# Transformer block with sparse and sliding-window attention and gated feed-forward

A Trainium2 kernel in raw Bass, and a series of changes to it. Each change is traced through the code, then its result is given.

The attention phase walks 56 items, 8 of kind "c" that cover a pair of heads and 48 of kinds "s", "w" and "b" that cover one head each. For a head item the Tensor engine puts scores in `banks[0]` to `banks[3]`, VectorE adds a table and takes the row minimum into `prob[n % 3]` and `stats`, ScalarE takes the exponential, and `normalise` scales the blocks while Pool scales the last one. The Tensor engine then transposes the blocks into the upper banks, ScalarE copies them to `pT` or `pT_b`, and `products` accumulates the output in `banks[7]`, which `out_hi` and `out_lo` split into `act_hi` and `act_lo`. Each engine has its own queue, and semaphore counts taken from tables such as `NORM_BEFORE`, `COPY_BEFORE` and `PV_BEFORE` order one stage behind another. Projections run before this phase; the output matmuls start in its last trips, and the feed-forward ones follow.

## The inputs

The reference program's inputs, by name, type and shape:

~~~text
x: float32 [1, 512, 2048]
rel_bias: float32 [32, 32]
norm_mix: float32 [1, 2048]
norm_ffn: float32 [1, 2048]
w_in: float32 [1, 2048, 3888]
b_in: float32 [1, 3888]
cmp_pos_k: float32 [1, 32, 64]
cmp_pos_v: float32 [1, 32, 64]
cmp_k_w1: float32 [1, 2048, 256]
cmp_k_w2: float32 [1, 256, 64]
cmp_v_w1: float32 [1, 2048, 256]
cmp_v_w2: float32 [1, 256, 64]
sinks: float32 [1, 16]
w_out: float32 [1, 2048, 2048]
w_gate: float32 [1, 2048, 5632]
w_up: float32 [1, 2048, 5632]
w_down: float32 [1, 5632, 2048]
norm_final: float32 [2048]
~~~

## The kernel

This version passes the check below. Parts that the changes do not touch are left out, as marked.

~~~python
import math
from contextlib import ExitStack
import numpy as np
import concourse.bass as bass
from concourse import mybir
F32 = mybir.dt.float32
F32R = mybir.dt.float32r
ALU = mybir.AluOpType
ACT = mybir.ActivationFunctionType
AX = mybir.AxisListType
P = 128
SEQ = 512
D_MODEL = 2048
HEAD_DIM = 64
NSA_HEADS = 16
NSA_KV = 4
SWA_HEADS = 16
HEADS = NSA_HEADS + SWA_HEADS
CMP_LEN = 32
CMP_STRIDE = 16
CMP_HIDDEN = 4 * HEAD_DIM
SWA_WINDOW = 128
NUM_BUCKETS = 32
REL_MAX_DISTANCE = 1024
D_FF = 5632
RMS_EPS = 1e-5
MASKED = 1e30
SCALE = HEAD_DIM ** -0.5
KT = D_MODEL // P
TT = SEQ // P
N_CMP = (SEQ - CMP_LEN) // CMP_STRIDE + 1
UNIT_KT = 4
UNIT_COLS = 512
UNIT = UNIT_KT * UNIT_COLS
RAW = 4
RING = 2
FF_BLOCKS = D_FF // UNIT_COLS
Q_A, Q_B, K_S, V_S, K_W, V_W, K_B, V_B, K_C, V_C, GATE = 0, 8, 16, 18, 20, 22, 24, 25, 26, 28, 30
PROJ_TILES = 31
N_GATES = 3 * NSA_HEADS
IN_RUNS = [(1024, 512, K_C), (1536, 512, K_S), (2048, 512, K_W), (2560, P, GATE), (3632, 256, K_B),
           (0, 512, Q_A), (512, 512, Q_A + 4), (2608, 512, Q_B), (3120, 512, Q_B + 4)]
NSA_COLS = P * TT * (TT + 1) // 2
def bucket_of_distance():
    exact = NUM_BUCKETS // 2
    d = np.arange(SEQ)
    ratio = np.log(np.maximum(d, 1).astype(np.float32) / np.float32(exact)) / np.float32(
        math.log(REL_MAX_DISTANCE / exact))
    large = exact + (ratio * np.float32(NUM_BUCKETS - exact)).astype(np.int32)
    return np.where(d < exact, d, np.minimum(large, NUM_BUCKETS - 1))
def in_units():
    units = []
    for g, (c0, n, tile) in enumerate(IN_RUNS):
        kt = UNIT // n
        units += [(g, k, kt, c0, n, tile) for k in range(0, KT, kt)]
    return units
IN_UNITS = in_units()
N_IN = len(IN_UNITS)
OUT0 = N_IN
N_OUT = 4 * (D_MODEL // UNIT_COLS)
FF0 = OUT0 + N_OUT
LOOP0 = FF0 + 8
PER_BLOCK = 12
LOOPS = FF_BLOCKS - 2
TAIL0 = LOOP0 + PER_BLOCK * LOOPS
IN_GROUPS = len(IN_RUNS)
IN_LAST = [max(n for n, u in enumerate(IN_UNITS) if u[0] == g) for g in range(IN_GROUPS)]
IN_TILES = [n // P for _, n, _ in IN_RUNS]
OUT_GROUP0 = IN_GROUPS + 1
FF_GROUP0 = OUT_GROUP0 + 4
LOOP_GROUP0 = FF_GROUP0 + 2
GROUPS_PER_BLOCK = 6
TAIL_GROUP0 = LOOP_GROUP0 + GROUPS_PER_BLOCK * LOOPS
def tiles_before(group):
    return sum(IN_TILES[:group]) + 4 * max(0, group - OUT_GROUP0)
ITEMS = []
for _pair in range(NSA_HEADS // 2):
    ITEMS += [("c", 2 * _pair)] + [(_b, 2 * _pair + _o) for _b in "sw" for _o in (0, 1)]
for _h in range(NSA_HEADS, HEADS):
    ITEMS += [("b", _h)]
N_ITEMS = len(ITEMS)
ROUNDS = HEADS // 4
def counts(per_item):
    total = [0]
    for item in ITEMS:
        total.append(total[-1] + per_item(item))
    return total
EXP_BEFORE = counts(lambda it: {"c": 1, "b": 5}.get(it[0], 4))
NORM_BEFORE = counts(lambda it: 1 if it[0] == "c" else 3)
COPY_BEFORE = counts(lambda it: {"c": 1, "b": 2}.get(it[0], 3))
HEAD_INDEX = counts(lambda it: it[0] != "c")
PV_RUNS = [x for x, (kind, h) in enumerate(ITEMS) if kind == "c" or h % 2]
PV_BEFORE = counts(lambda it: 1 if it[0] == "c" or it[1] % 2 else 0)
OUT_AFTER = [x for x, (kind, h) in enumerate(ITEMS) if kind in "wb" and h % 2]
def first_item(round_):
    return next(x for x, (_, h) in enumerate(ITEMS) if h // 4 == round_)
def last_item(head):
    return max(x for x, (kind, h) in enumerate(ITEMS) if h == head or (kind == "c" and h == head))
def key_columns(kind, i):
    if kind == "b":
        return (0, [0]) if i == 0 else (P + 2 * P * (i - 1), [i - 1, i])
    return P * i * (i + 1) // 2, list(range(i + 1))
T_BANK = {"n": [(0, 0), (1, 0), (2, 0), (1, 384)], "b": [(0, 0), (0, 256), (1, 0), (1, 256)]}
T_SBUF = {"n": [0, 512, 1024, 896], "b": [0, 256, 512, 768]}
T_COPIES = {"n": [(0, 0, 512), (1, 512, 512), (2, 1024, 256)], "b": [(0, 0, 512), (1, 512, 384)]}
ITEM_OF = [x for x, (kind, _) in enumerate(ITEMS) if kind != "c"]
STACK_BEFORE = [0]
for _r in range(ROUNDS):
    STACK_BEFORE.append(STACK_BEFORE[-1] + (8 if 4 * _r < NSA_HEADS else 6))
PREP_AFTER = {6: ["hidden0"], 9: ["hidden1"], 10: ["hidT0"], 16: ["hidT1", "kc", "gates"],
              17: ["vc"], 20: ["v0", "v1", "v2", "v3"], 24: ["v4"]}
PREP = {name: n + 1 for n, name in enumerate(sum(PREP_AFTER.values(), []))}
BIAS_W = SEQ + P
def build(nc, x, rel_bias, norm_mix, norm_ffn, w_in, b_in, cmp_pos_k, cmp_pos_v, cmp_k_w1,
# ... lines 115 to 117 left out
    xT_dram = nc.dram_tensor("xT_scratch", [KT, P, SEQ], F32).ap()
    bias_dram = nc.dram_tensor("bias_scratch", [HEADS, P, BIAS_W], F32)
    with ExitStack() as ctx:
        def sb(name, shape, dt=F32):
            return ctx.enter_context(nc.sbuf_tensor(name, shape, dt))
        def sem(name):
            return ctx.enter_context(nc.semaphore(name))
# ... lines 125 to 143 left out
        with nc.sbuf_tensor("proj_kv", [P, PROJ_TILES - K_S, SEQ], F32) as proj_kv:
# ... lines 145 to 149 left out
        banks = [ctx.enter_context(nc.psum_tensor(f"bank{i}", [P, SEQ], F32)) for i in range(8)]
        SETS = [banks[0:4], banks[4:8]]
        def tile_of(t):
            return proj_q[:, t, :] if t < K_S else proj_kv[:, t - K_S, :]
# ... lines 154 to 168 left out
        ROWS_C = NSA_KV * N_CMP
# ... lines 170 to 231 left out
        kc_made = sem("kc_made")
        prep_done = sem("prep_done")
        table_in = [sem(f"table_in{s}") for s in range(4)]
        stack_hi = sem("stack_hi")
        stack_lo = sem("stack_lo")
        scored = sem("scored")
        masked = sem("masked")
        exped = sem("exped")
        normed = sem("normed")
        factor_made = sem("factor_made")
        last_normed = sem("last_normed")
        transposed = sem("transposed")
        copied = sem("copied")
        pv_done = sem("pv_done")
        o_hi = sem("o_hi")
        o_lo = sem("o_lo")
        y_in = sem("y_in")
        gate_silu = sem("gate_silu")
        gate_ready = sem("gate_ready")
        ff_staged = sem("ff_staged")
# ... lines 252 to 261 left out
        ALL_READ = tiles_before(IN_GROUPS)
        SPLIT_AT = first_item(ROUNDS - 1) + 1
        RESIDUAL_ORDER = [(k, (ff_hi, ff_lo)) for k in range(4)] + [
            (k % KT, (act_hi, act_lo)) for k in range(4, KT + 4)]
        CONSTS = 14
        COPIES = 8
        BIAS_SAVED = 16 * 2 * (P // COPIES)
        FIRST_B = next(x for x, (kind, _) in enumerate(ITEMS) if kind == "b")
        C_LAST = max(x for x, (kind, _) in enumerate(ITEMS) if kind == "c")
        OUT_READ = tiles_before(FF_GROUP0)
        V_TILES = [(0, V_S, banks[4]), (1, V_S + 1, banks[5]), (2, V_W, banks[6]),
# ... lines 273 to 295 left out
        READ_TAIL = OUT_READ + 4 + 20 * LOOPS
        READ_PER_BLOCK = 4 * 5
        def unit_at(step):
            if step < N_IN:
                return IN_UNITS[step][2], IN_UNITS[step][4]
            return UNIT_KT, UNIT_COLS
        def raw_unit(slot, kt=UNIT_KT, cols=UNIT_COLS):
            return raw[:, slot, :].rearrange("p (t c) -> p t c", t=kt)
        def rows(w, r0, kt, c0, cols):
            return w[bass.ds(r0, kt * P), bass.ds(c0, cols)].rearrange("(t p) c -> p t c", p=P)
        block = ctx.enter_context(nc.Block())
        @block.sync
        def _(sp):
            def load(src, step, i=0, per=0, kt=UNIT_KT):
                slot = step % RAW
                if step >= RAW:
                    sp.wait_ge(lo_done, step - RAW + 1 + per * i)
                sp.dma_start(raw_unit(slot, kt), src).then_inc(raw_in[slot], 16)
            def load_in(step):
                _, k, kt, c0, n, _ = IN_UNITS[step]
                load(rows(w_in, P * k, kt, c0, n), step, kt=kt)
            def load_x(c):
                if c >= 2:
                    sp.wait_ge(xT_ready, 4 * (c - 1))
                sp.dma_start(x_chunk[c % 2], x[:, UNIT_COLS * c:UNIT_COLS * (c + 1)].rearrange(
                    "(i p) c -> p i c", p=P)).then_inc(x_in[c % 2], 16)
# ... lines 322 to 356 left out
            def load_out(n):
                load(rows(w_out, UNIT_COLS * (n % 4), UNIT_KT, UNIT_COLS * (n // 4), UNIT_COLS),
                     OUT0 + n)
            def load_table(h):
                if h >= 4:
                    sp.wait_ge(masked, 4 * (last_item(h - 4) + 1))
                if h == NSA_HEADS:
                    sp.wait_ge(pv_done, PV_BEFORE[C_LAST] + 1)
                first = 0 if h < NSA_HEADS else 2 * P
                sp.dma_start((tables if h < NSA_HEADS else tables_b)[:, h % 4, :],
                             bass.AP(bias_dram, h * P * BIAS_W + P - 1 + first,
                                     [[BIAS_W - 1, P], [1, SEQ - first]])).then_inc(table_in[h % 4], 16)
            sp.wait_ge(bias_saved, BIAS_SAVED)
            for h in range(HEADS):
                load_table(h)
                if h == NSA_HEADS + 3:
                    sp.wait_ge(pv_done, PV_BEFORE[FIRST_B])
                    load_out(0)
                    load_out(1)
                if h == HEADS - 4:
# ... lines 377 to 379 left out
                    sp.dma_start(yT[:, :, :], xT_dram.rearrange("k p c -> p k c"))\
                      .then_inc(y_in, 16)
            sp.wait_ge(pv_done, len(PV_RUNS))
            for n in range(2, N_OUT):
                load_out(n)
# ... lines 385 to 410 left out
            sp.wait_ge(out_saved, 16 * TT)
        @block.gpsimd
        def _(pool):
            nc.gpsimd.memset(ident[:, :], 0.0).then_inc(setup_pool, 1)
            nc.gpsimd.memset(valid[:, :], 1.0).then_inc(setup_pool, 1)
            pool.wait_ge(setup_pool, 2)
            nc.gpsimd.affine_select(out=ident[:, :], in_=ident[:, :], compare_op=ALU.not_equal,
                                    fill=1.0, base=0, pattern=[[-1, P]], channel_multiplier=1)\
              .then_inc(ident_made, 1)
            nc.gpsimd.affine_select(out=valid[:, :], in_=valid[:, :], compare_op=ALU.is_ge,
                                    fill=0.0, base=-(CMP_LEN - 1), pattern=[[0, 1]],
                                    channel_multiplier=1).then_inc(valid_made, 1)
            for k in range(KT):
                pool.wait_ge(x_staged, k + 1)
                if k >= 2:
                    pool.wait_ge(square_added, k - 1)
                nc.gpsimd.tensor_tensor(square[k % 2], x_stage[k % 2], x_stage[k % 2], ALU.mult)\
                  .then_inc(squared, 1)
            for x in ITEM_OF:
                n = HEAD_INDEX[x]
                off, keys = key_columns(ITEMS[x][0], TT - 1)
                p = prob[n % 3][:, off:off + P * len(keys)]
                pool.wait_ge(factor_made, n + 1)
                nc.gpsimd.tensor_scalar(p, p, stats[:, n % 4, 2, TT - 1:TT], None, ALU.mult)\
                  .then_inc(last_normed, 1)
            def scale_gate(base, i=0):
                for t in range(4):
                    pool.wait_ge(gate_silu, base + t + 1 + i * 4)
                    nc.gpsimd.tensor_tensor(ff_gate[:, t, :], ff_gate[:, t, :], rstd, ALU.mult)\
                      .then_inc(gate_ready, 1)
            scale_gate(0)
            with pool.Fori(0, LOOPS) as i:
                scale_gate(4, i)
            scale_gate(4 * (FF_BLOCKS - 1))
        @block.scalar
        def _(act):
            def split_hi(step, i=0, per=0):
                kt, cols = unit_at(step)
                act.wait_ge(raw_in[step % RAW], 16 * (step // RAW + 1) + 16 * (per // RAW) * i)
                if step >= RING:
                    act.wait_ge(unit_done, step - RING + 1 + per * i)
                nc.scalar.activation(w_hi[:, step % RING, 0:kt * cols],
                                     raw[:, step % RAW, 0:kt * cols], ACT.Copy)\
                  .then_inc(hi_done, 1)
            def input_tiles(c):
# ... lines 456 to 473 left out
            def root(n):
                act.wait_ge(mean_ready, n)
                nc.scalar.activation(square[0], sumsq, ACT.Sqrt).then_inc(root_ready, 1)
            def add_bias(g):
                for t in range(IN_TILES[g]):
                    n = tiles_before(g) + t + 1
                    act.wait_ge(bank_read, n)
                    p = tile_of(IN_RUNS[g][2] + t)
                    nc.scalar.activation(p, p, ACT.Identity,
                                         bias=b_tile[:, IN_RUNS[g][2] + t:IN_RUNS[g][2] + t + 1])\
                      .then_inc(biased, 1)
            def stack_hi_of(r):
                if r >= 2:
                    act.wait_ge(scored, 4 * first_item(r - 1))
                for src, dst, scale in stack_sources(r)[0]:
                    nc.scalar.activation(dst, src, ACT.Copy, scale=scale).then_inc(stack_hi, 1)
            act.dma_start(vec_rows[32:32 + KT, :], norm_mix[0].rearrange("(r c) -> r c", c=P))\
               .then_inc(consts_in, 16)
# ... lines 492 to 532 left out
            def exps(x):
# ... lines 534 to 540 left out
                for i in range(TT):
                    act.wait_ge(masked, 4 * x + i + 1)
                    off, keys = key_columns(kind, i)
                    p = prob[n % 3][:, off:off + P * len(keys)]
                    nc.scalar.activation(p, p, ACT.Exp, scale=-1.0, bias=stats[:, n % 4, 0, i:i + 1],
                                         accum_out=stats[:, n % 4, 1, i:i + 1]).then_inc(exped, 1)
                if kind == "b":
                    nc.scalar.activation(stats[:, n % 4, 2, :], stats[:, n % 4, 0, :], ACT.Exp,
                                         bias=sink_sb[:, 0, h - NSA_HEADS:h - NSA_HEADS + 1])\
                      .then_inc(exped, 1)
            def copies(x):
                kind, _ = ITEMS[x]
                act.wait_ge(transposed, x + 1)
                if kind == "c":
                    if x >= 5:
                        act.wait_ge(pv_done, PV_BEFORE[x - 5] + 1)
                    nc.scalar.activation(pcT, banks[4][:, :], ACT.Copy).then_inc(copied, 1)
                    return
                n = HEAD_INDEX[x]
                if kind == "b" and n - 4 < HEAD_INDEX[FIRST_B]:
                    act.wait_ge(pv_done, PV_BEFORE[FIRST_B])
                elif n >= 4:
                    act.wait_ge(pv_done, PV_BEFORE[ITEM_OF[(n - 4) | 1]] + 1)
                for b, dst, cols in T_COPIES["b" if kind == "b" else "n"]:
                    dst_t = (pT_b if kind == "b" else pT)[n % 4]
                    nc.scalar.activation(dst_t[:, dst:dst + cols], banks[4 + b][:, 0:cols],
                                         ACT.Copy).then_inc(copied, 1)
            def out_hi(x):
                act.wait_ge(pv_done, PV_BEFORE[x] + 1)
                nc.scalar.activation(act_hi[:, ITEMS[x][1] // 2, :], banks[7][:, :], ACT.Copy)\
                  .then_inc(o_hi, 1)
            act.wait_ge(unit_done, N_IN)
            next_round = 1
            for x in range(N_ITEMS + 3):
                if x < N_ITEMS:
                    exps(x)
                    if next_round < ROUNDS and x == first_item(next_round - 1) + 2:
                        stack_hi_of(next_round)
                        next_round += 1
                if x == SPLIT_AT:
                    act.wait_ge(scored, 4 * first_item(ROUNDS - 1))
                    split_hi(OUT0)
                if 2 <= x <= N_ITEMS + 1:
                    copies(x - 2)
                if x - 3 in OUT_AFTER:
                    out_hi(x - 3)
                if x == N_ITEMS + 1:
                    act.wait_ge(scored, 4 * N_ITEMS)
                    split_hi(OUT0 + 1)
            def residual_tiles(n0):
                for n in range(n0, n0 + 4):
                    k, dst = RESIDUAL_ORDER[n]
                    if n >= 2:
                        act.wait_ge(act_lo_done, KT + n - 1)
                    nc.scalar.activation(ff_stage[:, n % 2, :], yT[:, k, :], ACT.Copy,
                                         scale=g_ffn[:, k:k + 1]).then_inc(xg_staged, 1)
                    act.wait_ge(xg_staged, KT + n + 1)
                    nc.scalar.activation(dst[0][:, k, :], ff_stage[:, n % 2, :], ACT.Copy)\
                      .then_inc(act_hi_done, 1)
            for step in range(OUT0 + 2, OUT0 + N_OUT + 2):
# ... lines 601 to 603 left out
                if step == OUT0 + N_OUT + 1:
                    act.wait_ge(unit_done, FF0)
                    residual_tiles(4)
                if step >= OUT0 + 5 and (step - 2 - OUT0) % 4 == 3:
                    q = (step - 2 - OUT0) // 4
                    for c in range(4 * q, 4 * q + 4):
# ... lines 610 to 614 left out
            def silu(base, i=0):
                for t in range(4):
                    act.wait_ge(bank_read, base + t + 1 + i * READ_PER_BLOCK)
                    nc.scalar.activation(ff_gate[:, t, :], ff_gate[:, t, :], ACT.Silu)\
                      .then_inc(gate_silu, 1)
            def ff_hi_of(base, i=0, dst=ff_hi):
                for t in range(4):
                    act.wait_ge(ff_staged, base + t + 1 + i * 4)
                    nc.scalar.activation(dst[:, t, :], ff_stage[:, t % 3, :], ACT.Copy)\
                      .then_inc(ff_hi_done, 1)
# ... lines 625 to 661 left out
            for i in (2, 3):
                nc.scalar.activation(out_rows[:, i, :], out_rows[:, i, :], ACT.Copy,
                                     scale=stats[:, 0, 1, i:i + 1]).then_inc(out_scaled[1], 1)
        @block.vector
        def _(dve):
            chain = [0]
            def then(ins):
                chain[0] += 1
                ins.then_inc(dve_chain, 1)
                dve.wait_ge(dve_chain, chain[0])
            def split_lo(step, i=0, per=0):
                kt, cols = unit_at(step)
                dve.wait_ge(hi_done, step + 1 + per * i)
                n = kt * cols
                nc.vector.tensor_tensor(w_lo[:, step % RING, 0:n], raw[:, step % RAW, 0:n],
                                        w_hi[:, step % RING, 0:n].bitcast(F32), ALU.subtract)\
                  .then_inc(lo_done, 1)
            def add_square(k, n):
                dve.wait_ge(squared, n + 1)
                if k == 0:
                    nc.vector.tensor_copy(sumsq, square[n % 2]).then_inc(square_added, 1)
                else:
                    dve.wait_ge(square_added, n)
                    nc.vector.tensor_tensor(sumsq, sumsq, square[n % 2], ALU.add)\
                      .then_inc(square_added, 1)
            def input_tiles(c):
                for k in range(4 * c, 4 * c + 4):
                    dve.wait_ge(act_hi_done, k + 1)
                    nc.vector.tensor_tensor(act_lo[:, k, :], xg_stage[k % 2],
                                            act_hi[:, k, :].bitcast(F32), ALU.subtract)\
                      .then_inc(act_lo_done, 1)
                    add_square(k, k)
            def newton(mean, root_of, y, t, made=None):
                then(nc.vector.reciprocal(y, root_of))
                then(nc.vector.tensor_tensor(t, y, y, ALU.mult))
                then(nc.vector.tensor_tensor(t, t, mean, ALU.mult))
                then(nc.vector.tensor_scalar(t, t, -0.5, 1.5, ALU.mult, ALU.add))
                if made is None:
                    then(nc.vector.tensor_tensor(y, y, t, ALU.mult))
                else:
                    nc.vector.tensor_tensor(y, y, t, ALU.mult).then_inc(made, 1)
                    dve.wait_ge(made, 1)
            def mean_square(bank, n):
                dve.wait_ge(sum_ready, n)
                dve.wait_ge(square_added, KT * n)
                nc.vector.tensor_scalar(sumsq, bank[:, :], 1.0 / D_MODEL, RMS_EPS, ALU.mult, ALU.add)\
                  .then_inc(mean_ready, 1)
            def rstd_of(n):
                dve.wait_ge(mean_ready, n)
                dve.wait_ge(root_ready, n)
                newton(sumsq, square[0], rstd, square[1])
            def scale_group(g):
                dve.wait_ge(unit_done, IN_LAST[g] + 1)
                if IN_RUNS[g][2] in (K_S, K_W):
                    dve.wait_ge(prep_pe, PREP["hidden0" if IN_RUNS[g][2] == K_S else "hidden1"])
                if IN_RUNS[g][2] == K_B:
                    for s in range(2):
                        dve.wait_ge(x_saved[s], 16 * KT // 2)
                for t in range(IN_TILES[g]):
                    nc.vector.tensor_tensor(tile_of(IN_RUNS[g][2] + t), SETS[g % 2][t][:, :], rstd,
                                            ALU.mult).then_inc(bank_read, 1)
            nc.vector.memset(ones[:, :], 1.0).then_inc(ones_made, 1)
            nc.vector.memset(kc_hi[:, :, :].bitcast(F32), 0.0).then_inc(ones_made, 1)
# ... lines 725 to 777 left out
            def prepare(step):
# ... lines 779 to 789 left out
                elif step == 15:
                    dve.wait_ge(gate_exp, 1)
                    g_rows = tile_of(GATE)[0:N_GATES, :]
                    then(nc.vector.tensor_scalar(g_rows, g_rows, 1.0, None, ALU.add))
                    nc.vector.reciprocal(g_rows, g_rows).then_inc(gate_made, 1)
                elif step == 18:
                    dve.wait_ge(prep_pe, PREP["hidT1"])
# ... lines 797 to 807 left out
                    nc.vector.tensor_tensor(kc_lo[:, :, 0:N_CMP], kc_ps,
                                            kc_hi[:, :, 0:N_CMP].bitcast(F32), ALU.subtract)\
                      .then_inc(kc_made, 1)
                    dve.wait_ge(prep_pe, PREP["gates"])
                    dve.wait_ge(valid_made, 1)
                    then(nc.vector.tensor_copy(gates[:, :, :].rearrange("p i g -> p (i g)"),
# ... lines 814 to 833 left out
            def stack_lo_of(r):
                if r >= 2:
                    dve.wait_ge(scored, 4 * first_item(r - 1))
                for n, src, hi, dst, scale in stack_sources(r)[1]:
                    dve.wait_ge(stack_hi, STACK_BEFORE[r] + n)
                    nc.vector.scalar_tensor_tensor(dst, src, scale, hi.bitcast(F32), ALU.mult,
                                                   ALU.subtract).then_inc(stack_lo, 1)
            def mask_scores(x):
                kind, h = ITEMS[x]
                if kind == "c":
                    dve.wait_ge(scored, 4 * x + 4)
                    for o in range(2):
                        dve.wait_ge(table_in[(h + o) % 4], 16 * (h // 4 + 1))
                    if x >= 5:
                        dve.wait_ge(transposed, x - 4)
                    ps = banks[0][:, 0:256].rearrange("p (i h c) -> p i h c", i=TT, h=2)
                    for i in range(TT):
                        n = 8 * i + 7
                        tab = tables[:, h % 4:h % 4 + 2, :]
                        tab = bass.AP(tab.tensor, tab.offset + SEQ - P - P * i + CMP_LEN - 1,
                                      [list(tab.ap[0]), [SEQ, 2], [CMP_STRIDE, n]])
                        last = nc.vector.tensor_tensor(score_c[:, i, :, 0:n], ps[:, i, :, 0:n], tab,
                                                       ALU.add)
                        if i < TT - 1:
                            last.then_inc(masked, 1)
                    then(last)
                    least = cstats[:, 0, :].rearrange("p (i h) -> p i h", i=TT)
                    then(nc.vector.tensor_reduce(least, score_c, AX.X, ALU.min))
                    nc.vector.tensor_tensor(
                        prob_c[:, :, h % 4:h % 4 + 2, :],
                        least.unsqueeze(3).to_broadcast([P, TT, 2, 32]), score_c, ALU.subtract)\
                      .then_inc(masked, 1)
                    return
                n = HEAD_INDEX[x]
                if kind != "w":
                    dve.wait_ge(table_in[h % 4], 16 * (h // 4 + 1))
                if n >= 3:
                    dve.wait_ge(transposed, ITEM_OF[n - 3] + 1)
                if n >= 4:
                    dve.wait_ge(normed, NORM_BEFORE[ITEM_OF[n - 4]] + 3)
                    dve.wait_ge(last_normed, n - 3)
                for i in range(TT):
                    off, keys = key_columns(kind, i)
                    cols = P * len(keys)
                    dve.wait_ge(scored, 4 * x + i + 1)
                    first = banks[i][:, 0:cols]
                    init = 3e38
                    tab = tables[:, h % 4, SEQ - cols:SEQ]
                    if kind == "b":
                        init = sink_sb[:, 1, h - NSA_HEADS:h - NSA_HEADS + 1]
                        tab = tables_b[:, h % 4, 2 * P - cols:2 * P]
                    nc.vector.tensor_tensor_reduce(
                        prob[n % 3][:, off:off + cols], first, tab, 1.0, init, ALU.add, ALU.min, stats[:, n % 4, 0, i:i + 1])\
                      .then_inc(masked, 1)
            def normalise(x):
                kind, h = ITEMS[x]
                if kind == "c":
                    p = prob_c[:, :, h % 4:h % 4 + 2, :]
                    dve.wait_ge(exped, EXP_BEFORE[x] + 1)
                    total = cstats[:, 1, :].rearrange("p (i h) -> p i h", i=TT)
                    rec = cstats[:, 2, :].rearrange("p (i h) -> p i h", i=TT)
                    then(nc.vector.tensor_reduce(total, p, AX.X, ALU.add))
                    then(nc.vector.reciprocal(rec, total))
                    g = gates[:, :, 3 * h:3 * h + 6].rearrange("p i (h b) -> p i h b", b=3)[:, :, :, 0]
                    then(nc.vector.tensor_tensor(rec, rec, g, ALU.mult))
                    nc.vector.tensor_tensor(p, p, rec.unsqueeze(3).to_broadcast([P, TT, 2, 32]),
                                            ALU.mult).then_inc(normed, 1)
                    return
                n = HEAD_INDEX[x]
                dve.wait_ge(exped, EXP_BEFORE[x] + (5 if kind == "b" else 4))
                total, rec = stats[:, n % 4, 1, :], stats[:, n % 4, 2, :]
                if kind == "b":
                    then(nc.vector.tensor_tensor(total, total, rec, ALU.add))
                    last = nc.vector.reciprocal(rec, total)
                else:
                    then(nc.vector.reciprocal(rec, total))
                    g = 3 * h + (1 if kind == "s" else 2)
                    last = nc.vector.tensor_tensor(rec, rec, gates[:, :, g], ALU.mult)
                last.then_inc(factor_made, 1)
                dve.wait_ge(factor_made, n + 1)
                for i in range(TT - 1):
                    off, keys = key_columns(kind, i)
                    p = prob[n % 3][:, off:off + P * len(keys)]
                    nc.vector.tensor_scalar(p, p, rec[:, i:i + 1], None, ALU.mult)\
                      .then_inc(normed, 1)
            def out_lo(x):
                m = OUT_AFTER.index(x)
                dve.wait_ge(o_hi, m + 1)
                t = ITEMS[x][1] // 2
                nc.vector.tensor_tensor(act_lo[:, t, :], banks[7][:, :],
                                        act_hi[:, t, :].bitcast(F32), ALU.subtract)\
                  .then_inc(o_lo, 1)
            for step in range(5, N_IN + 2):
                if step < N_IN:
                    split_lo(step)
                if step - 2 in IN_LAST:
                    scale_group(IN_LAST.index(step - 2))
                prepare(step)
            dve.wait_ge(kc_made, 2)
            dve.wait_ge(gate_made, 2)
            next_round = 1
            for x in range(N_ITEMS + 3):
                if x < N_ITEMS:
                    mask_scores(x)
                if 1 <= x <= N_ITEMS:
                    normalise(x - 1)
                if x < N_ITEMS and next_round < ROUNDS and x == first_item(next_round - 1) + 2:
                    stack_lo_of(next_round)
                    next_round += 1
                if x == SPLIT_AT:
                    split_lo(OUT0)
                if x - 3 in OUT_AFTER:
                    out_lo(x - 3)
                if x == N_ITEMS + 1:
                    split_lo(OUT0 + 1)
            def residual_tiles(n0):
                for n in range(n0, n0 + 4):
                    k, dst = RESIDUAL_ORDER[n]
                    dve.wait_ge(act_hi_done, KT + n + 1)
                    nc.vector.tensor_tensor(dst[1][:, k, :], ff_stage[:, n % 2, :],
                                            dst[0][:, k, :].bitcast(F32), ALU.subtract)\
                      .then_inc(act_lo_done, 1)
            for step in range(OUT0 + 2, OUT0 + N_OUT + 2):
# ... lines 957 to 971 left out
            def gate_out(group, base_unit, i=0):
                dve.wait_ge(unit_done, base_unit + PER_BLOCK * i)
                for t in range(4):
                    nc.vector.tensor_tensor(ff_gate[:, t, :], SETS[group % 2][t][:, :], rstd, ALU.mult)\
                      .then_inc(bank_read, 1)
            def ff_out(group, base_unit, base, i=0, dst=(ff_hi, ff_lo)):
                dve.wait_ge(unit_done, base_unit + PER_BLOCK * i)
                for t in range(5):
                    if t < 4:
# ... lines 981 to 983 left out
                        nc.vector.tensor_tensor(ff_stage[:, t % 3, :], SETS[group % 2][t][:, :],
                                                ff_gate[:, t, :], ALU.mult).then_inc(ff_staged, 1)
                    if t >= 1:
                        dve.wait_ge(ff_hi_done, base + t + i * 4)
# ... lines 988 to 990 left out
            def down_out(group, base_unit, q, i=0):
                dve.wait_ge(unit_done, base_unit + PER_BLOCK * i)
                for t in range(4):
                    nc.vector.tensor_tensor(yT[:, 4 * q + t, :], yT[:, 4 * q + t, :],
                                            SETS[group % 2][t][:, :], ALU.add)\
                      .then_inc(bank_read, 1)
# ... lines 997 to 1028 left out
            for q in range(4):
                for i in range(TT):
                    dve.wait_ge(out_squared, 4 * q + i + 1)
                    cols = slice(UNIT_COLS * q, UNIT_COLS * (q + 1))
                    nc.vector.tensor_tensor(out_rows[:, i, cols], SETS[q % 2][i][:, :],
                                            g_final[:, cols], ALU.mult).then_inc(out_copied, 1)
            mean, rows_rstd, t = stats[:, 0, 0, :], stats[:, 0, 1, :], stats[:, 0, 2, :]
            then(nc.vector.tensor_reduce(mean, squares_by_row[:, :, :], AX.X, ALU.add))
# ... lines 1037 to 1042 left out
            for i in (0, 1):
                nc.vector.tensor_scalar(out_rows[:, i, :], out_rows[:, i, :], rows_rstd[:, i:i + 1],
                                        None, ALU.mult).then_inc(out_scaled[0], 1)
        @block.tensor
        def _(pe):
            def unit(step, x_hi, x_lo, dst, first, last, i=0, per=0, kt=UNIT_KT, cols=UNIT_COLS):
                pe.wait_ge(lo_done, step + 1 + per * i)
                wh = w_hi[:, step % RING, 0:kt * cols].rearrange("p (t c) -> p t c", t=kt)
# ... lines 1051 to 1059 left out
                done.then_inc(unit_done, 1)
            def act_unit(step, k0, dst, kt=UNIT_KT, cols=UNIT_COLS, i=0, per=0):
                unit(step, lambda t: act_hi[:, k0 + t, :], lambda t: act_lo[:, k0 + t, :], dst,
                     k0 == 0, k0 + kt == KT, i, per, kt, cols)
            def in_unit(step):
                g, k, kt, _, n, _ = IN_UNITS[step]
                if g == 0:
                    pe.wait_ge(act_lo_done, k + kt)
                if k == 0 and g >= 2:
                    pe.wait_ge(bank_read, tiles_before(g - 1))
                act_unit(step, k, SETS[g % 2], kt, n)
            def transpose_input(c):
                pe.wait_ge(x_in[c % 2], 16 * (c // 2 + 1))
                for k in range(4 * c, 4 * c + 4):
                    if k >= 4:
                        pe.wait_ge(xg_staged, k - 3)
                    for i in range(TT):
                        t = nc.tensor.transpose(SETS[1][k % 4][:, P * i:P * (i + 1)],
                                                x_chunk[c % 2][:, i, P * (k % 4):P * (k % 4 + 1)],
                                                ident[:, :])
                    t.then_inc(xT_ready, 1)
            def sum_squares(bank, n):
                pe.wait_ge(square_added, KT * n)
                nc.tensor.matmul(bank[:, :], ones[:, :], sumsq, start=True, stop=True)\
                  .then_inc(sum_ready, 1)
# ... lines 1085 to 1164 left out
            def score(x):
# ... lines 1166 to 1169 left out
                def queries(head, i):
                    at = SEQ * (head % 4) + P * i
                    return w_hi[:, slot, at:at + P]
# ... lines 1173 to 1185 left out
                for i in range(TT):
                    if ITEMS[x - 1][0] != "c":
                        pe.wait_ge(masked, 4 * (x - 1) + i + 1)
                    elif i == 0:
# ... lines 1190 to 1193 left out
                    n = 2 * P if kind == "b" else max(2 * P, P * (i + 1))
                    for at in (k_hi + SEQ, k_hi):
                        last = nc.tensor.matmul(banks[i][:, 0:n], queries(h, i),
                                                w_lo[:, slot, at + k0:at + k0 + n],
                                                start=at != k_hi, stop=at == k_hi)
                    last.then_inc(scored, 1)
            def transpose_probs(x):
                kind, h = ITEMS[x]
                pe.wait_ge(copied, COPY_BEFORE[x])
                if kind == "c":
                    pe.wait_ge(normed, NORM_BEFORE[x] + 1)
                    for i in range(TT):
                        last = nc.tensor.transpose(
                            banks[4][:, P * i:P * (i + 1)],
                            prob_c[:, i, :, :].rearrange("p h c -> p (h c)"), ident[:, :])
                    last.then_inc(transposed, 1)
                    return
                n = HEAD_INDEX[x]
                where = T_BANK["b" if kind == "b" else "n"]
                for i in range(TT):
                    if i < TT - 1:
                        pe.wait_ge(normed, NORM_BEFORE[x] + i + 1)
                    else:
                        pe.wait_ge(last_normed, n + 1)
                    off, keys = key_columns(kind, i)
                    for m, j in enumerate(keys):
                        b, col = where[j]
                        col += P * (i - j)
                        last = nc.tensor.transpose(banks[4 + b][:, col:col + P],
                                                   prob[n % 3][:, off + P * m:off + P * (m + 1)],
                                                   ident[:, :])
                last.then_inc(transposed, 1)
            def products(x):
                kind, h = ITEMS[x]
                h -= h % 2
                pe.wait_ge(copied, COPY_BEFORE[x + 1])
                if kind in "cb":
                    pe.wait_ge(o_lo, sum(y < x for y in OUT_AFTER))
                if kind == "c":
                    for e in range(2):
                        last = nc.tensor.matmul(banks[7][64 * e:64 * e + 64, :],
                                                vc_pad[:, h // 4, h % 4 + e, :], pcT, start=True,
                                                stop=False, skip_group_check=True)
                    last.then_inc(pv_done, 1)
                    return
                n = HEAD_INDEX[x]
                kv = (h - NSA_HEADS) // 8 if kind == "b" else h // 4
                v = tile_of({"s": V_S, "w": V_W, "b": V_B}[kind] + (0 if kind == "b" else kv // 2))
                for j in range(TT):
                    cols = min(2 * P, SEQ - P * j) if kind == "b" else SEQ - P * j
                    at = T_SBUF["b" if kind == "b" else "n"][j]
                    for e in range(2):
                        slot = (n - 1 + e) % 4
                        vcol = P * j + 64 * (kv % 2)
                        last = nc.tensor.matmul(
                            banks[7][64 * e:64 * e + 64, P * j:P * j + cols],
                            v[:, vcol:vcol + 64], (pT_b if kind == "b" else pT)[slot][:, at:at + cols],
                            start=kind == "b" and j == 0, stop=kind != "s" and j == TT - 1,
                            skip_group_check=True)
                last.then_inc(pv_done, 1)
            def out_unit(n):
                q, k = n // 4, n % 4
                g = OUT_GROUP0 + q
                if q == 0:
                    pe.wait_ge(o_lo, 4 * k + 4)
                elif q >= 2 and k == 0:
                    pe.wait_ge(bank_read, tiles_before(g - 1))
                act_unit(OUT0 + n, 4 * k, SETS[g % 2])
            pe.wait_ge(bank_read, ALL_READ)
            pe.wait_ge(prep_done, 1)
            for x in range(N_ITEMS + 3):
# ... lines 1265 to 1268 left out
                if x == N_ITEMS + 1:
                    pe.wait_ge(masked, 4 * N_ITEMS)
                    out_unit(0)
                if x - 3 in PV_RUNS:
# ... lines 1273 to 1286 left out
            pe.wait_ge(mean_ready, 2)
            pe.wait_ge(act_lo_done, KT + len(RESIDUAL_ORDER))
            for k in range(4):
                act_unit(FF0 + 4 + k, 4 * k, SETS[(FF_GROUP0 + 1) % 2])
            def down(step, group, i=0, per=0, x=(ff_hi, ff_lo)):
                unit(step, lambda t: x[0][:, t, :], lambda t: x[1][:, t, :], SETS[group % 2],
                     True, True, i, per)
# ... lines 1294 to 1330 left out
_INS = ["x", "rel_bias", "norm_mix", "norm_ffn", "w_in", "b_in", "cmp_pos_k", "cmp_pos_v",
        "cmp_k_w1", "cmp_k_w2", "cmp_v_w1", "cmp_v_w2", "sinks", "w_out", "w_gate", "w_up",
        "w_down", "norm_final"]
def kernel(**inputs):
# ... lines 1335 to 1338 left out
    for name in _INS:
        a = np.ascontiguousarray(inputs[name])
        arrays[f"in_{name}"] = a
        args[name] = nc.dram_tensor(f"in_{name}", a.shape, mybir.dt.from_np(a.dtype),
                                    kind="ExternalInput").ap()
    shape = inputs["x"].shape
    args["out"] = nc.dram_tensor("out_rows_dram", shape, F32, kind="ExternalOutput").ap()
# ... lines 1346 to 1349 left out
~~~

## The check

Each version is built for the chip and then run in the instruction-level simulator with its race detector on. The run must end, and the outputs must be finite and agree with the reference within bounds. A version can fail by a data race (a PSUM bank conflict among them), a semaphore race, a deadlock, NaN or inf, wrong values, a read of memory that it has not written, or a refusal by the build. The simulator fills memory that was never written with NaN and refuses most reads of bytes that still belong to an earlier tile.

## Change 1, to the kernel above

~~~diff
--- before.py
+++ after.py
@@ -870,8 +870,7 @@
                 if n >= 3:
                     dve.wait_ge(transposed, ITEM_OF[n - 3] + 1)
                 if n >= 4:
-                    dve.wait_ge(normed, NORM_BEFORE[ITEM_OF[n - 4]] + 3)
-                    dve.wait_ge(last_normed, n - 3)
+                    dve.wait_ge(normed, NORM_BEFORE[ITEM_OF[n - 4]] + 4)
                 for i in range(TT):
                     off, keys = key_columns(kind, i)
                     cols = P * len(keys)
~~~

In `mask_scores`, the waits on `normed` at +3 and on `last_normed` at `n - 3` become one wait on `normed` at +4. Two things are to be checked: whether Pool's access to `prob` and `stats` for head index n - 4 is ordered before `mask_scores` reuses those slots, and whether the `normed` increments needed for the new count are issued before the Vector queue reaches that wait.

For head index n - 4, Pool rewrites the last block of `prob[(n - 4) % 3]`, reads its factor from `stats`, and brings `last_normed` to n - 3. `transpose_probs` of that item waits for this count before its last transposes and its `transposed` increment. The `prob` slot is retaken by `mask_scores` for n - 1, which waits for `transposed` at `ITEM_OF[n - 4] + 1`. The `stats` slot is retaken for n, which waits for `ITEM_OF[n - 3] + 1`, a count that itself followed `last_normed` at n - 2. Both of Pool's accesses therefore lie behind the kept `transposed` wait.

`NORM_BEFORE` still counts 3 per head item, so +4 asks for the first increment of item `ITEM_OF[n - 4] + 1`. For n = 4, x is 6 and the wait is 5: one from item 0, three from item 1, one from `normalise(2)`, issued in trip 3. For n = 7, x is 9 and the wait is 14, reached by the "c" item 5 in trip 6. That item is never later than x - 3 and is normalised by trip x - 2, so the increment stands ahead of the wait.

Verdict: it passes the check.

Result: the version passed the check.

## Change 2, to the kernel above

~~~diff
--- before.py
+++ after.py
@@ -87,7 +87,8 @@
     return total
 EXP_BEFORE = counts(lambda it: {"c": 1, "b": 5}.get(it[0], 4))
 NORM_BEFORE = counts(lambda it: 1 if it[0] == "c" else 3)
-COPY_BEFORE = counts(lambda it: {"c": 1, "b": 2}.get(it[0], 3))
+COPY_BEFORE = counts(lambda it: 1 if it[0] == "c" else 2)
+THIRD_BEFORE = counts(lambda it: it[0] in "sw")
 HEAD_INDEX = counts(lambda it: it[0] != "c")
 PV_RUNS = [x for x, (kind, h) in enumerate(ITEMS) if kind == "c" or h % 2]
 PV_BEFORE = counts(lambda it: 1 if it[0] == "c" or it[1] % 2 else 0)
@@ -239,6 +240,7 @@
         exped = sem("exped")
         normed = sem("normed")
         factor_made = sem("factor_made")
+        third_copied = sem("third_copied")
         last_normed = sem("last_normed")
         transposed = sem("transposed")
         copied = sem("copied")
@@ -561,7 +563,7 @@
                     act.wait_ge(pv_done, PV_BEFORE[FIRST_B])
                 elif n >= 4:
                     act.wait_ge(pv_done, PV_BEFORE[ITEM_OF[(n - 4) | 1]] + 1)
-                for b, dst, cols in T_COPIES["b" if kind == "b" else "n"]:
+                for b, dst, cols in T_COPIES["b" if kind == "b" else "n"][0:2]:
                     dst_t = (pT_b if kind == "b" else pT)[n % 4]
                     nc.scalar.activation(dst_t[:, dst:dst + cols], banks[4 + b][:, 0:cols],
                                          ACT.Copy).then_inc(copied, 1)
@@ -916,6 +918,14 @@
                     p = prob[n % 3][:, off:off + P * len(keys)]
                     nc.vector.tensor_scalar(p, p, rec[:, i:i + 1], None, ALU.mult)\
                       .then_inc(normed, 1)
+            def copy_third(x):
+                n = HEAD_INDEX[x]
+                dve.wait_ge(transposed, x + 1)
+                if n >= 4:
+                    dve.wait_ge(pv_done, PV_BEFORE[ITEM_OF[(n - 4) | 1]] + 1)
+                b, dst, cols = T_COPIES["n"][2]
+                nc.vector.tensor_copy(pT[n % 4][:, dst:dst + cols], banks[4 + b][:, 0:cols])\
+                  .then_inc(third_copied, 1)
             def out_lo(x):
                 m = OUT_AFTER.index(x)
                 dve.wait_ge(o_hi, m + 1)
@@ -937,6 +947,8 @@
                     mask_scores(x)
                 if 1 <= x <= N_ITEMS:
                     normalise(x - 1)
+                if 2 <= x <= N_ITEMS + 1 and ITEMS[x - 2][0] in "sw":
+                    copy_third(x - 2)
                 if x < N_ITEMS and next_round < ROUNDS and x == first_item(next_round - 1) + 2:
                     stack_lo_of(next_round)
                     next_round += 1
@@ -1200,6 +1212,8 @@
             def transpose_probs(x):
                 kind, h = ITEMS[x]
                 pe.wait_ge(copied, COPY_BEFORE[x])
+                if THIRD_BEFORE[x]:
+                    pe.wait_ge(third_copied, THIRD_BEFORE[x])
                 if kind == "c":
                     pe.wait_ge(normed, NORM_BEFORE[x] + 1)
                     for i in range(TT):
@@ -1227,6 +1241,8 @@
                 kind, h = ITEMS[x]
                 h -= h % 2
                 pe.wait_ge(copied, COPY_BEFORE[x + 1])
+                if THIRD_BEFORE[x + 1]:
+                    pe.wait_ge(third_copied, THIRD_BEFORE[x + 1])
                 if kind in "cb":
                     pe.wait_ge(o_lo, sum(y < x for y in OUT_AFTER))
                 if kind == "c":
~~~

The third probability copy of each "s" and "w" item moves from ScalarE's `copies` to a new VectorE function, `copy_third`, with its own semaphore. Two things are to be checked: whether `copied` and `third_copied` together order every reuse of `banks[6]` and read of `pT` after the copies, and whether `copy_third`'s waits on `transposed` and `pv_done` depend on nothing later in the Vector queue.

For "s" and "w" items `transpose_probs` writes 256 columns of `banks[6]`, and `copy_third` moves them to `pT[n % 4][:, 1024:1280]`. ScalarE now adds 1 to `copied` for a "c" item and 2 for any other, as the new `COPY_BEFORE` counts, and `third_copied` rises once per "s" or "w" item, 32 in all. `transpose_probs(x)` waits for `THIRD_BEFORE[x]`, so all earlier reads of `banks[6]` have ended before it is written again. `products(x)` waits for `COPY_BEFORE[x + 1]` and `THIRD_BEFORE[x + 1]`, which include item x, so both slots it reads are complete.

In Vector trip x, `copy_third(x - 2)` waits for the transposes of item x - 2. Those need `normed` and `factor_made` from `normalise(x - 2)`, issued in trip x - 1, and `third_copied` for items up to x - 3, issued by trip x - 1. The `pv_done` wait names head index `(n - 4) | 1`, whose `products` is the last reader of slot `n % 4`. That item is at least three before x - 2, and its copies come from earlier trips. Every increment needed is ahead of its wait.

Verdict: it passes the check.

Result: the version passed the check.

## Change 3, on top of change 1

~~~diff
--- before.py
+++ after.py
@@ -40,7 +40,8 @@
 N_GATES = 3 * NSA_HEADS
 IN_RUNS = [(1024, 512, K_C), (1536, 512, K_S), (2048, 512, K_W), (2560, P, GATE), (3632, 256, K_B),
            (0, 512, Q_A), (512, 512, Q_A + 4), (2608, 512, Q_B), (3120, 512, Q_B + 4)]
-NSA_COLS = P * TT * (TT + 1) // 2
+P_OFF = [0, 128, 384, 768]
+NSA_COLS = 1280
 def bucket_of_distance():
     exact = NUM_BUCKETS // 2
     d = np.arange(SEQ)
@@ -63,6 +64,7 @@
 PER_BLOCK = 12
 LOOPS = FF_BLOCKS - 2
 TAIL0 = LOOP0 + PER_BLOCK * LOOPS
+N_UNITS = TAIL0 + 16
 IN_GROUPS = len(IN_RUNS)
 IN_LAST = [max(n for n, u in enumerate(IN_UNITS) if u[0] == g) for g in range(IN_GROUPS)]
 IN_TILES = [n // P for _, n, _ in IN_RUNS]
@@ -86,7 +88,7 @@
         total.append(total[-1] + per_item(item))
     return total
 EXP_BEFORE = counts(lambda it: {"c": 1, "b": 5}.get(it[0], 4))
-NORM_BEFORE = counts(lambda it: 1 if it[0] == "c" else 3)
+NORM_BEFORE = counts(lambda it: 1 if it[0] == "c" else 4)
 COPY_BEFORE = counts(lambda it: {"c": 1, "b": 2}.get(it[0], 3))
 HEAD_INDEX = counts(lambda it: it[0] != "c")
 PV_RUNS = [x for x, (kind, h) in enumerate(ITEMS) if kind == "c" or h % 2]
@@ -238,8 +240,6 @@
         masked = sem("masked")
         exped = sem("exped")
         normed = sem("normed")
-        factor_made = sem("factor_made")
-        last_normed = sem("last_normed")
         transposed = sem("transposed")
         copied = sem("copied")
         pv_done = sem("pv_done")
@@ -426,13 +426,6 @@
                     pool.wait_ge(square_added, k - 1)
                 nc.gpsimd.tensor_tensor(square[k % 2], x_stage[k % 2], x_stage[k % 2], ALU.mult)\
                   .then_inc(squared, 1)
-            for x in ITEM_OF:
-                n = HEAD_INDEX[x]
-                off, keys = key_columns(ITEMS[x][0], TT - 1)
-                p = prob[n % 3][:, off:off + P * len(keys)]
-                pool.wait_ge(factor_made, n + 1)
-                nc.gpsimd.tensor_scalar(p, p, stats[:, n % 4, 2, TT - 1:TT], None, ALU.mult)\
-                  .then_inc(last_normed, 1)
             def scale_gate(base, i=0):
                 for t in range(4):
                     pool.wait_ge(gate_silu, base + t + 1 + i * 4)
@@ -566,6 +559,7 @@
                     nc.scalar.activation(dst_t[:, dst:dst + cols], banks[4 + b][:, 0:cols],
                                          ACT.Copy).then_inc(copied, 1)
             def out_hi(x):
+                m = OUT_AFTER.index(x)
                 act.wait_ge(pv_done, PV_BEFORE[x] + 1)
                 nc.scalar.activation(act_hi[:, ITEMS[x][1] // 2, :], banks[7][:, :], ACT.Copy)\
                   .then_inc(o_hi, 1)
@@ -903,14 +897,12 @@
                 total, rec = stats[:, n % 4, 1, :], stats[:, n % 4, 2, :]
                 if kind == "b":
                     then(nc.vector.tensor_tensor(total, total, rec, ALU.add))
-                    last = nc.vector.reciprocal(rec, total)
+                    then(nc.vector.reciprocal(rec, total))
                 else:
                     then(nc.vector.reciprocal(rec, total))
                     g = 3 * h + (1 if kind == "s" else 2)
-                    last = nc.vector.tensor_tensor(rec, rec, gates[:, :, g], ALU.mult)
-                last.then_inc(factor_made, 1)
-                dve.wait_ge(factor_made, n + 1)
-                for i in range(TT - 1):
+                    then(nc.vector.tensor_tensor(rec, rec, gates[:, :, g], ALU.mult))
+                for i in range(TT):
                     off, keys = key_columns(kind, i)
                     p = prob[n % 3][:, off:off + P * len(keys)]
                     nc.vector.tensor_scalar(p, p, rec[:, i:i + 1], None, ALU.mult)\
@@ -1210,10 +1202,7 @@
                 n = HEAD_INDEX[x]
                 where = T_BANK["b" if kind == "b" else "n"]
                 for i in range(TT):
-                    if i < TT - 1:
-                        pe.wait_ge(normed, NORM_BEFORE[x] + i + 1)
-                    else:
-                        pe.wait_ge(last_normed, n + 1)
+                    pe.wait_ge(normed, NORM_BEFORE[x] + i + 1)
                     off, keys = key_columns(kind, i)
                     for m, j in enumerate(keys):
                         b, col = where[j]
~~~

Scaling of the last probability block moves from Pool to VectorE's `normalise`, `factor_made` and `last_normed` disappear, and a few constants and a local are added. Two things are to be checked: whether `then` completes `rec` before the `tensor_scalar` instructions read it, and whether every wait on `normed` agrees with four increments per item other than "c", including the one in `mask_scores`.

`then` puts a `dve_chain` increment on the instruction it receives and makes Vector wait for that count. In `normalise` the final write of `rec` now goes through it, as the reciprocal for "b" and as the multiply by `gates` for "s" and "w". The Trainium skill's VectorE page says a per-partition scalar read directly behind its producer comes back stale without a semaphore; here the `dve_chain` wait stands between them, so each `tensor_scalar` takes a finished `rec[:, i:i + 1]`.

The loop is `range(TT)`, so a head item adds 4 to `normed` and a "c" item adds 1, the figures in the new `NORM_BEFORE`. `transpose_probs` waits for `NORM_BEFORE[x] + i + 1` with i from 0 to 3, so the fourth increment covers the block Pool used to scale. `mask_scores` waits for `NORM_BEFORE[ITEM_OF[n - 4]] + 4`, exactly the end of the item with head index n - 4; for n = 4 that is 5. That item is at most x - 4 and is normalised by trip x - 3, ahead of the wait. `NSA_COLS` stays 1280, and `OUT_AFTER.index(x)` runs only for members of `OUT_AFTER`.

Verdict: it passes the check.

Result: the version passed the check.
